# A change to a kernel

A Trainium2 kernel in raw Bass. Each change is traced through the code before it is run; then its result is given, and at the end why.

## The inputs

From the reference program:

~~~python
D_MODEL = 1024
BATCH = 1
SEQ = 256
DEPTH = 2
F32 = jnp.float32
RMS_EPS = 1e-6
NEG = -1e30
N_ATTN_HEADS = 8
ATTN_HEAD_DIM = 64
ATTN_WIDTH = N_ATTN_HEADS * ATTN_HEAD_DIM
REL_BUCKETS = 32
REL_MAX_DIST = 1024
SSD_HEADS = 24
SSD_HEAD_DIM = 64
SSD_INNER = SSD_HEADS * SSD_HEAD_DIM
SSD_GROUPS = 4
SSD_STATE = 128
SSD_CONV = 4
SSD_CHUNK = 128
SSD_XBC = SSD_INNER + 2 * SSD_GROUPS * SSD_STATE
SWA_KV_HEADS = 2
SWA_WINDOW = 128
SWA_BLOCK = 128
GDN_HEADS = 12
GDN_HEAD_DIM = 128
GDN_INNER = GDN_HEADS * GDN_HEAD_DIM
GDN_CONV = 4
GDN_CHUNK = 64
MOBA_BLOCK = 256
MOBA_TOPK = 3
MOBA_QBLOCK = 128
FFN_DIM = 2816
FFN_CONV = 3
MIX_WIDTH = SSD_INNER + ATTN_WIDTH
AB_SIZES = (SSD_INNER, SSD_XBC, SSD_HEADS, ATTN_WIDTH, SWA_KV_HEADS * ATTN_HEAD_DIM, SWA_KV_HEADS * ATTN_HEAD_DIM)
AB_COLS = sum(AB_SIZES)
AB_SPLITS = tuple(int(v) for v in np.cumsum(AB_SIZES)[:-1])
CD_COLS = sum(CD_SIZES)
CD_SPLITS = tuple(int(v) for v in np.cumsum(CD_SIZES)[:-1])
~~~

The reference program's inputs, by name, type and shape:

~~~text
x: float32 [1, 256, 1024]
c: float32 [1, 1024]
rel_bias: float32 [32, 8]
norm_w: float32 [2, 4, 1024]
ada_w: float32 [2, 1024, 6144]
ada_b: float32 [2, 6144]
ab_w_in: float32 [1, 1024, 4888]
ab_w_out: float32 [1, 2048, 1024]
ssd_conv_w: float32 [1, 4, 2560]
ssd_conv_b: float32 [1, 2560]
ssd_dt_bias: float32 [1, 24]
ssd_a_log: float32 [1, 24]
ssd_d: float32 [1, 24]
ssd_norm_w: float32 [1, 1536]
swa_sinks: float32 [1, 8]
cd_w_in: float32 [1, 1024, 7704]
cd_w_out: float32 [1, 2048, 1024]
gdn_conv_w: float32 [1, 4, 4608]
gdn_dt_bias: float32 [1, 12]
gdn_a_log: float32 [1, 12]
gdn_norm_w: float32 [1, 128]
ffn_w_up: float32 [2, 1024, 5632]
ffn_conv_w: float32 [2, 3, 5632]
ffn_conv_b: float32 [2, 5632]
ffn_w_down: float32 [2, 2816, 1024]
~~~

## The kernel

This version passes the check below. Parts that the changes do not touch are left out, as marked.

~~~python
from contextlib import ExitStack
import numpy as np
import concourse.bass as bass
from concourse import mybir
F32 = mybir.dt.float32
F32R = mybir.dt.float32r
ACT = mybir.ActivationFunctionType
ALU = mybir.AluOpType
AX = mybir.AxisListType
ds = bass.ds
P = 128
D_MODEL, SEQ = 1024, 256
# ... lines 13 to 17 left out
GH, GD, GC = 12, 128, 64
# ... lines 19 to 44 left out
PRM_G = -(-PRM_COLS // P)
ROW = {"dt_bias0": 0, "a_log0": 24, "d": 48, "sinks": 72, "dt_bias1": 80, "a_log1": 92}
ROW_COLS = 104
LEVELS = 6
CST, CST_COLS = {}, 0
for _name, _n in (("ident", 128), ("ident_wrap", 64), ("eps", 2), ("ones", 128), ("triu", 128), ("triu_chunk", 128), ("same_chunk", 128),
                  ("keep", 128), ("keep_chunk", 64), ("level", LEVELS * 64),
                  ("ident_chunk", 64), ("pick", 255)):
# ... lines 53 to 55 left out
def constants():
    c = np.zeros((P, CST_COLS), np.float32)
    p, f = np.arange(P)[:, None], np.arange(P)[None, :]
    put = lambda name, v: c.__setitem__((slice(None), slice(CST[name], CST[name] + v.shape[1])), v)
    put("ident", np.eye(P))
# ... lines 61 to 63 left out
    put("triu_chunk", (p <= f) & (p // GC == f // GC))
    put("same_chunk", p // GC == f // GC)
    put("keep", np.where(f >= p, -NEG, NEG))
    s, t = p % GC, np.arange(GC)[None, :]
    put("keep_chunk", np.where(t >= s, -NEG, NEG))
    for lv in range(LEVELS):
        b = 1 << lv
        m = (s // (2 * b) == t // (2 * b)) & (s // b % 2 == 0) & (t // b % 2 == 1)
        c[:, CST["level"] + lv * GC:CST["level"] + (lv + 1) * GC] = m
    put("ident_chunk", s == t)
# ... lines 74 to 87 left out
def build(nc, w_dram, ada_dram, x_dram, prm_dram, row_dram, cst_dram, bucket_dram, rel_dram, scratch, out_dram):
    with ExitStack() as ctx:
        sem = lambda name: ctx.enter_context(nc.semaphore(name))
        cursor = [-(-nc.sbuf_base // 32) * 32]
        def sb(name, shape, dt=F32, at=None):
            size = int(np.prod(shape[1:])) * 4
            off = cursor[0] if at is None else at
            t = nc.alloc_sbuf_tensor_at(name, [P] + list(shape[1:]), dt, offset=off)
# ... lines 96 to 102 left out
        KB = 1024
# ... lines 104 to 148 left out
        rel = sb("rel", [P, 8], at=arena + 20 * KB + PRM_G * 512)
# ... lines 150 to 171 left out
        NS = NB * GH
        v_tok = sb("v_tok", [P, NB, GH, GD], at=arena + 48 * KB)
        k_tok = sb("k_tok", [P, NB, GH, GD], at=arena + 36 * KB)
        attn_t = sb("attn_t", [P, NS, GC], at=arena + 60 * KB)
        state = sb("state", [P, GH, GD], at=arena + 72 * KB)
        dec = sb("dec", [P, NS, GC], at=at_lo + 12 * KB)
        sys_t = sb("sys_t", [P, NS, GC], at=arena + 72 * KB)
        inv = sb("inv", [P, NS, GC], at=at_hi + 12 * KB)
        step_y = sb("step_y", [P, NS, GC], at=at_hi)
        inv_t = sb("inv_t", [P, NS, GC], at=at_lo + 12 * KB)
        off = sb("off", [P, NS, GC], at=arena + 66 * KB)
        egc = sb("egc", [P, NS, P], at=extra)
        q_sq = sb("q_sq", [P, 3, 2, SEQ], at=at_hi + 8 * KB)
        k_junk = sb("k_junk", [P, 4, GD], at=at_hi)
        resid = sb("resid", [P, 2, 2, 4, GD], at=at_hi)
        v_new = sb("v_new", [P, 2, 3, 4, GD], at=at_lo)
        o_tok = sb("o_tok", [P, NB, GH, GD], at=extra)
        o_sq = sb("o_sq", [P, 3, 4, GD], at=at_hi + 8 * KB)
        o_t = sb("o_t", [P, 3, 4, P], at=arena)
        PB = [ctx.enter_context(nc.psum_tensor(f"proj{i}", [P, 512], F32)) for i in range(4)]
        AB = [ctx.enter_context(nc.psum_tensor(f"acc{i}", [P, 512], F32)) for i in range(4)]
        BANKS = PB + AB
        ada_ps = AB[3]
        def C(name, a=0, n=None, p0=0, p1=P):
            n = n or 128
            return cst[p0:p1, CST[name] + a:CST[name] + a + n]
        EPS = cst[:, CST["eps"]:CST["eps"] + 1]
        acc = lambda k: AB[k // 2][:, (k % 2) * SEQ:(k % 2 + 1) * SEQ]
        y_bank = lambda a, b: AB[2 * b + a]
        tile_at = lambda k: 18 + k if k < 4 else k - 4
        in_landed = [sem(f"in_landed{i}") for i in range(6)]
        ada_early = sem("ada_early")
        ada_mids, ada_late = sem("ada_mids"), sem("ada_late")
        bias_vec_stored, hankel_landed, out_stored = sem("bias_vec_stored"), sem("hankel_landed"), sem("out_stored")
        w_landed = [sem(f"w_landed{i}") for i in range(4)]
        ada_landed = [sem(f"ada_landed{i}") for i in range(8)]
        w_rounded, w_split, w_used = sem("w_rounded"), sem("w_split"), sem("w_used")
# ... lines 209 to 215 stand in the diff
            sem(n) for n in ("y_first", "y_sqd", "y_part", "y_root", "y_scaled", "x_ready"))
        x_sq, x_part, x_root, x_diag, x_turned, h_plain, h_scaled, h_rounded, h_ready = (
            sem(n) for n in ("x_sq", "x_part", "x_root", "x_diag", "x_turned", "h_plain", "h_scaled", "h_rounded", "h_ready"))
        z_silu = sem("z_silu")
        dt_read, conv_first, conv_taps, conv_done = (sem(n) for n in ("dt_read", "conv_first", "conv_taps", "conv_done"))
        copied = sem("copied")
        dt_copied, dt_turned, v0_copied, v0_turned = (sem(n) for n in ("dt_copied", "dt_turned", "v0_copied", "v0_turned"))
        up_first, up_taps, gelu_done, prod_done, g_rounded, g_ready = (
            sem(n) for n in ("up_first", "up_taps", "gelu_done", "prod_done", "g_rounded", "g_ready"))
        s_scored, s_biased, s_max, s_exp, s_norm = (sem(n) for n in ("s_scored", "s_biased", "s_max", "s_exp", "s_norm"))
        s_turned, s_copied, s_out, s_rounded, s_ready = (
            sem(n) for n in ("s_turned", "s_copied", "s_out", "s_rounded", "s_ready"))
        gate_abs, gate_exp, gate_ln, gate_ready = (sem(n) for n in ("gate_abs", "gate_exp", "gate_ln", "gate_ready"))
        d_item_mm, d_item, d_cum_mm, d_cum, d_tail, d_xd = (sem(n) for n in ("ssd_item_mm", "ssd_item", "ssd_cum_mm", "ssd_cum", "ssd_tail", "ssd_xd"))
        d_stepped = sem("ssd_stepped")
        d_decay_mm, d_masked, d_diff, d_shifted, d_decay, d_mmat, d_y_mm, d_y = (
            sem(n) for n in ("ssd_decay_mm", "ssd_masked", "ssd_diff", "ssd_shifted", "ssd_decay", "ssd_mmat", "ssd_y_mm", "ssd_y"))
        d_gated, d_sq, d_sum, d_root, d_inv, d_spread, d_mix, d_rounded, mix_ready = (
            sem(n) for n in ("ssd_gated", "ssd_sq", "ssd_sum", "ssd_root", "ssd_inv", "ssd_spread", "ssd_mix", "ssd_rounded", "mix_ready"))
        q_sqd, q_summed, q_read, k_sqd, k_root, k_scaled = (
            sem(n) for n in ("q_sqd", "q_summed", "q_read", "k_sqd", "k_root", "k_scaled"))
        v_turned, v_copied, k_turned, k_copied = (sem(n) for n in ("v_turned", "v_copied", "k_turned", "k_copied"))
        g_cum_mm, g_cum, g_tail, g_tot = (sem(n) for n in ("gdn_cum_mm", "gdn_cum", "gdn_tail", "gdn_total"))
        g_decay_mm, g_diff, g_decay, g_gram_mm, g_gram = (
            sem(n) for n in ("gdn_decay_mm", "gdn_diff", "gdn_decay", "gdn_gram_mm", "gdn_gram"))
# ... lines 241 to 246 stand in the diff
        zeroed, resid_zeroed = sem("zeroed"), sem("resid_zeroed")
        o_sqd, o_root, o_scaled, o_turned, o_mixed, o_rounded = (
            sem(n) for n in ("o_sqd", "o_root", "o_scaled", "o_turned", "o_mixed", "o_rounded"))
        o_split = sem("o_split")
        freed = {}
        totals = {}
        for name, (n0, cnt) in PARTS.items():
            key = {"dt": (dt_read, 1), "conv": (conv_taps, 3), "up": (up_taps, 2)}.get(name[:-1], (copied, 1))
            if name[:-1] in ("out", "down"):
                continue
            for n in range(n0, n0 + cnt):
                at = totals.get(name[:-1] if key[1] > 1 else str(key[0]), 0) + key[1]
                totals[name[:-1] if key[1] > 1 else str(key[0])] = at
                freed[n] = (key[0], at, key[1])
        def bank_id(n):
            name = next(q for q, (n0, cnt) in PARTS.items() if n0 <= n < n0 + cnt)
            if name == "z1":
                return 6 if n >= PARTS["z1"][0] + 4 else 1
            return n % 4 if name[:-1] in ("dt", "conv", "up") else n % 2
        banks = {n: BANKS[bank_id(n)] for n in freed}
        before = {n: max((m for m in freed if m < n and bank_id(m) == bank_id(n)), default=None) for n in freed}
        def units(e, name, step):
            cnt = PARTS[name][1]
            for k in range(min(4, cnt)):
                step(k, 0, k)
# ... lines 272 to 296 left out
        def S(name, a=0, n=48, p0=0, p1=P):
# ... lines 298 to 302 left out
        def bc(ap, *shape):
            return ap.broadcast_to(list(shape))
# ... lines 305 to 332 left out
        row_half = lambda c: slice(c % 2 * GC, c % 2 * GC + GC)
        DIFF_ON_DVE = (2, 5, 8, 11)
        SCAN = [(c, g) for c in range(SEQ // GC) for g in range(GH // 4)]
        block = ctx.enter_context(nc.Block())
        @block.sync
        def _(sp):
# ... lines 339 to 370 left out
            sp.dma_start(rel[0:32, :], rel_dram).then_inc(in_landed[4], 16)
# ... lines 372 to 400 left out
            sp.wait_ge(s_ready, 4)
# ... lines 402 to 445 left out
            for q, (b, c) in enumerate(((0, slice(0, D_MODEL)), (1, slice(0, 512)), (1, slice(512, D_MODEL)))):
# ... lines 447 to 450 left out
        def _(pe):
            def mm(out, a, b, start=True, stop=True):
                return pe.matmul(out, a, b, start=start, stop=stop, skip_group_check=True)
            def ada_quad(i):
# ... lines 455 to 466 left out
                for k in range(8):
                    if i == 3 and k == 4:
                        landed()
                    for j in range(4):
                        last = mm(quad_rows(i)[32 * j:32 * j + 32, :], bc(c_cols[:, k:k + 1], P, 32), ada_slots(4 * i + j)[0][:, 0, k],
                                  k == 0, k == 7)
                last.then_inc(ada_rows_mm, 1)
            def ada_turn(i):
                pe.wait_ge(ada_copied, i + 1)
                mm(PB[3][:, 4 * i:4 * i + 4], ada_rows[:, i % 2], cst[:, CST["ident"]:CST["ident"] + P:32]).then_inc(ada_added, 4)
            def ada_sums(m, bank):
                p = ada_group(m)
                pe.wait_ge(ada_terms, 8 * p + 8)
                for q in range(len(ADA_GROUPS[p])):
                    last = mm(bank[:, m + q:m + q + 1], ada_buffer(p)[:, q], C("ones", 0, 1))
# ... lines 482 to 510 left out
            def turn_dt(layer):
                bank = banks[PARTS[f"dt{layer}"][0]]
                pe.wait_ge(dt_copied, layer + 1)
                for b in range(NB):
                    last = mm(bank[:, SEQ + 24 * b:SEQ + 24 * b + 24], dt_rows[:, b * P:b * P + P], C("ident", 0, 24))
# ... lines 516 to 558 left out
            def accumulate(post, some):
                name = POSTS[post]
                n0, cnt = PARTS[name]
                def products(k, a, b):
                    s, t = tile_at(k) if cnt == MIX_T else k, slice(b * P, b * P + P)
# ... lines 564 to 598 left out
            def spread_gain(post):
                layer, which = post // 2, 2 * (post % 2) + 1
                pe.wait_ge(gain_made, 4 * layer + which + 1)
                for k in range(DT):
                    last = mm(G_BANKS[post][k // 4][:, (k % 4) * P:(k % 4) * P + P], bc(gain[:, layer, which, k:k + 1], P, P), C("ident"))
# ... lines 604 to 611 left out
            def column_sums(out, tile, col, start, stop):
                for b in range(NB):
                    last = mm(out[:, 0:P], tile[:, b * P:b * P + P], C("pick", P - 1 - col - b), start and b == 0, stop)
                return last
            def spread_rows(out, cols):
                for b in range(NB):
                    last = mm(out[:, b * P:b * P + P], bc(cols[:, b:b + 1], P, P), C("ident"))
                return last
            def keep_busy(post, name, count):
# ... lines 621 to 624 left out
                for _ in range(count):
                    mm(banks[n][:, :], C("ident"), cst[:, 0:512])
            def attention(layer):
# ... lines 628 to 632 left out
                for h in range(AH):
# ... lines 634 to 639 left out
                    if layer == 0 and h == 2:
                        pe.wait_ge(v0_copied, 1)
                        for b in range(NB):
                            last = pe.transpose(banks[PARTS["v0"][0]][:, SEQ + b * P:SEQ + b * P + P], v_rows[:, b * P:b * P + P], C("ident"))
# ... lines 644 to 651 left out
                else:
# ... lines 653 to 657 left out
                    pe.wait_ge(g_gram, 2)
                pe.wait_ge(copied, last_copy[f"v{layer}"])
                def values(t):
                    pe.wait_ge(s_copied, n8 + 2 * t + 2)
                    if t >= 2:
                        pe.wait_ge(s_ready, 4 * layer + t - 1)
# ... lines 664 to 671 left out
                for h in range(AH):
# ... lines 673 to 675 left out
                    for b in range(3):
                        last = pe.transpose(AB[h % 3][:, b * P:b * P + P], scores[:, h, b * P:b * P + P], C("ident"))
                    last.then_inc(s_turned, 1)
                    if layer and h == 1:
                        pe.wait_ge(g_gram, 3)
                    if h in (2, 4, 6):
                        values(h // 2 - 1)
                    if layer and h == 1:
                        pe.wait_ge(g_gram, 4)
# ... lines 685 to 693 left out
                pe.wait_ge(s_ready, 4 * (layer + 1))
            def ssd_outputs(n):
# ... lines 696 to 699 left out
                for q in range(4):
                    h = h0 + q
                    p0 = SSD_P * (h % 2)
                    o, f = Y_BANK[n % 3][p0:p0 + SSD_P, (q // 2) * P:(q // 2 + 1) * P], slice(SSD_P * h, SSD_P * h + SSD_P)
# ... lines 704 to 707 left out
            def ssd():
# ... lines 709 to 713 left out
                for m in range(7):
                    bank = item(m)
                    for q in range(4):
                        t, b = 4 * (m % 3) + q, m // 3
                        src = conv0[:, t, b * P:b * P + P] if m < 6 else conv0[:, 12 + q, 0:P]
                        last = pe.transpose(bank[:, q * P:q * P + P], src, C("ident"))
                    last.then_inc(d_item_mm, 1)
                ada_quad(8)
                for b in range(NB):
                    bank = item(7 + b)
                    for g in range(SSD_G):
                        t = slice(b * P, b * P + P)
# ... lines 726 to 728 left out
                for b in range(NB):
                    mm(PB[2][:, 24 * b:24 * b + 24], C("triu"), S("da", 24 * b, 24))
                mm(PB[2][:, 48:72], C("ones"), S("da", 0, 24)).then_inc(d_cum_mm, 1)
# ... lines 732 to 738 left out
                def decay_rows(n):
# ... lines 740 to 742 left out
                    for q in range(4):
                        col = S("da", 24 * b + h0 + q, 1)
                        last = mm(AB[n % 2][:, q * P:q * P + P], bc(col, P, P), C("triu"))
# ... lines 746 to 760 left out
                def group_sums(g):
                    pe.wait_ge(d_sq, g + 1)
                    for k in range(3):
                        for q in range(4):
                            last = mm(PB[2][32 * q:32 * q + 32, 64 * g:64 * g + 64], C("ones", 0, 32), y_sq[:, g, k, 64 * q:64 * q + 64],
# ... lines 766 to 774 left out
                for half in range(2):
                    for q in range(4):
                        out = PB[half][:, :].rearrange("p (g t) -> p g t", g=2)[:, :, 64 * q:64 * q + 64]
                        last = mm(out, bc(C("ident", 32 * q, 1), P, P), group_inv[:, P * half:P * half + P].rearrange("p (g t) -> p g t", g=2))
                    last.then_inc(d_spread, 1)
                accumulate(0, (3,))
            def stacks(out, a, b, m):
                for q in range(8):
                    for j in range(2):
                        r = row_half(j)
                        last = mm(out[r, q * GC:q * GC + GC], a[r, 8 * m + q], b[r, 8 * m + q] if b is not None else C("ident_chunk", 0, GC, r.start, r.stop))
                return last
            def query_lengths(n):
                pe.wait_ge(q_sqd, n + 1)
                for e in range(2):
                    for b in range(NB):
                        col = 96 + b * GH + 2 * n + e
                        for j in range(2):
                            t = slice(b * P + (1 - j) * GC, b * P + (2 - j) * GC)
                            last = mm(PB[3][row_half(j), col:col + 1], q_sq[:, n % 3, e, t], C("ones", 0, 1))
                last.then_inc(q_summed, 1)
            def turn_keys(n):
# ... lines 797 to 800 left out
                for q in range(4):
                    b, h = (4 * n + q) // GH, (4 * n + q) % GH
                    last = pe.transpose(AB[n % 4][:, q * P:q * P + P], conv1[:, 12 + h, b * P:b * P + P], C("ident"))
                last.then_inc(k_turned, 1)
            def turn_values(n):
# ... lines 806 to 810 left out
                for q in range(4):
                    b, h = (4 * n + q) // GH, (4 * n + q) % GH
                    last = pe.transpose(AB[(n + 2) % 4][:, q * P:q * P + P], conv1[:, 24 + h, b * P:b * P + P], C("ident"))
                last.then_inc(v_turned, 1)
            def decay_sums():
                pe.wait_ge(gate_ready, 2)
                either = [bc(C("same_chunk", j * GC, 1), P, P) for j in range(2)]
                for q, summed in enumerate([C("triu_chunk"), C("same_chunk")] + either):
                    last = mm(PB[2][:, 24 * q:24 * q + 24], summed, S("da", 0, 24))
                last.then_inc(g_cum_mm, 1)
            def decays(n):
# ... lines 822 to 825 left out
                for q in range(4):
                    last = mm(AB[n % 4][:, q * P:q * P + P], bc(S("da", 4 * n + q, 1), P, P), C("triu_chunk"))
                last.then_inc(g_decay_mm, 1)
            def gram(m):
                for w, rhs in ((0, 12), (1, 0)):
                    for q in range(8):
                        b, h = (8 * m + q) // GH, (8 * m + q) % GH
                        for j in range(2):
                            t = slice(b * P + j * GC, b * P + j * GC + GC)
                            last = mm(GRAM_BANK[2 * m + w][j * GC:j * GC + GC, q * GC:q * GC + GC], conv1[:, 12 + h, t],
                                      conv1[:, rhs + h, t])
                    last.then_inc(g_gram_mm, 1)
            def gdn():
                pe.wait_ge(g_gram, 6)
                for lv in range(LEVELS):
                    for m in range(3):
                        if lv:
                            pe.wait_ge(i_off, 3 * lv + m + 1)
                            pe.wait_ge(i_inv, 3 * (lv - 1) + m + 1)
                        else:
                            pe.wait_ge(i_off, m + 1)
                        stacks(BANKS[m], off, inv if lv else None, m).then_inc(i_y_mm, 1)
                    if not lv:
                        continue
                    for m in range(3):
                        at = 3 * (lv - 1) + m + 1
# ... lines 852 to 854 left out
                        if lv < LEVELS - 1:
                            stacks(BANKS[3 + m], inv_t, step_y, m).then_inc(i_z_mm, 1)
                        stacks(BANKS[m], step_y, inv_t, m).then_inc(i_zt_mm, 1)
                pe.wait_ge(i_inv, 3 * LEVELS)
                pe.wait_ge(g_scaled, 4)
                def states(n):
# ... lines 861 to 868 left out
                    for q in range(4):
                        h = 4 * g + q
                        last = mm(BANKS[0][row_half(c), q * GD:q * GD + GD], conv1[:, 12 + h, c * GC:c * GC + GC], state[:, h])
                        mm(SCAN_O[n % 3][row_half(c + 1), q * GD:q * GD + GD], conv1[:, h, c * GC:c * GC + GC], state[:, h], q == 0, False)
                    last.then_inc(c_ks_mm, 1)
                def update(n):
# ... lines 875 to 880 left out
                    for q in range(4):
                        for e in range(2):
                            last = mm(BANKS[6 + n % 2][row_half(e), q * GD:q * GD + GD], k_tok[:, c // 2, 4 * g + q, e * GC:e * GC + GC], v_new[:, c % 2, g, q])
                    last.then_inc(c_u_mm, 1)
                def solve_and_read(n, m):
# ... lines 886 to 892 left out
                    for q in range(4):
                        if n < len(SCAN):
                            h = 4 * g + q
                            rows_ = slice(0, P) if n else row_half(c)
                            last = mm(BANKS[2 + n % 2][row_half(c), q * GD:q * GD + GD], inv_t[rows_, c // 2 * GH + h], resid[rows_, c % 2, n % 2, q])
                            if q == 3:
                                last.then_inc(c_tr_mm, 1)
                        if m >= 0:
                            c_, g_ = SCAN[m]
                            h = 4 * g_ + q
                            last = mm(SCAN_O[m % 3][row_half(c_ + 1), q * GD:q * GD + GD], attn_t[:, c_ // 2 * GH + h],
                                      v_new[:, c_ % 2, g_, q], not c_, True)
# ... lines 905 to 909 left out
                        states(n)
                    if n >= 2:
                        update(n - 2)
                    if n >= 1:
                        solve_and_read(n - 1, n - 2)
                pe.wait_ge(c_o, 12)
                for n, (g, b) in enumerate(OUT_STEPS):
                    if n % 2 == 0:
                        accumulate(2, (n // 2,))
                    pe.wait_ge(o_scaled, n + 1)
                    if n >= 3:
                        pe.wait_ge(o_mixed, n - 2)
                    for q in range(4):
                        last = mm(PB[1 + n % 3][:, q * P:q * P + P], o_tok[:, b, 4 * g + q], C("ident", GC, P))
                    last.then_inc(o_turned, 1)
                accumulate(2, (3,))
            pe.wait_ge(in_landed[0], 16)
            pe.wait_ge(in_landed[1], 16)
            for g in range(PRM_G):
                last = pe.transpose(PB[g // 4][:, (g % 4) * P:(g % 4 + 1) * P], prm_rows[:, g, :], C("ident"))
            last.then_inc(prm_turned, 1)
            pe.wait_ge(c_ready, 1)
            for i in range(4):
                ada_quad(i)
                if i:
# ... lines 935 to 941 stand in the diff
                if i == 1:
                    pe.wait_ge(vec_copied, 1)
                if i in (1, 2):
                    turn_x(0, i - 1, range(4))
            ada_turn(3)
            project_first(PARTS["dt0"][0], 0)
            project("conv0")
            pe.wait_ge(in_landed[5], 16)
            project("q0")
            project("k0")
            project("v0")
            attention(0)
            ssd()
            accumulate(0, range(4, MIX_T))
            keep_busy(0, "up0", 4)
            turn_x(1, 0, range(4))
            turn_x(1, 1, (0, 1))
            project_first(PARTS["up0"][0], 1)
            project("up0", done=2)
            accumulate(1, range(FT))
            keep_busy(1, "dt1", 4)
            turn_x(2, 0, range(4))
            turn_x(2, 1, (0, 1))
            project_first(PARTS["dt1"][0], 2)
            project("conv1", done=1)
# ... lines 967 to 1004 left out
        def _(act):
# ... lines 1006 to 1291 left out
            def gdn():
                flat = lambda ap: ap.rearrange("p a b -> p (a b)")
                for lv in range(1, LEVELS):
                    for m in range(3):
                        s8 = slice(8 * m, 8 * m + 8)
                        act.wait_ge(i_y_mm, 3 * lv + m + 1)
                        act.activation(flat(step_y[:, s8]), BANKS[m][:, :], ACT.Copy).then_inc(i_y, 1)
                        if 3 * (lv - 1) + m + 4 < ZT:
                            stream("z1", z_to_silu, some=(3 * (lv - 1) + m + 4,))
# ... lines 1301 to 1372 left out
            act.wait_ge(prm_ready, 1)
            act.activation(c_cols[:, :], prm[:, PRM["c"]:PRM["c"] + 8], ACT.Silu).then_inc(c_ready, 1)
# ... lines 1375 to 1393 left out
        def _(dve):
# ... lines 1395 to 1401 left out
            def split_half(n, a, i=0):
# ... lines 1403 to 1406 left out
                dve.tensor_tensor(lo, src, hi.bitcast(F32), ALU.subtract).then_inc(w_split, 1)
            def ada_term(m, k, i=0):
# ... lines 1409 to 1411 left out
                if k == 0:
# ... lines 1413 to 1416 left out
                    dve.tensor_scalar(dst, w, c_, None, ALU.mult).then_inc(ada_terms, 1)
                else:
                    dve.wait_ge(ada_terms, 8 * p + k + 8 * i)
                    dve.scalar_tensor_tensor(dst, w, c_, dst, ALU.mult, ALU.add).then_inc(ada_terms, 1)
# ... lines 1421 to 1465 left out
            def taps(dst, w, ps, width, done, base, between):
                for s in range(1, width):
# ... lines 1468 to 1471 left out
                    dve.scalar_tensor_tensor(dst(slice(s, SEQ)), ps(slice(0, SEQ - s)), w(width - 1 - s), dst(slice(s, SEQ)),
                                             ALU.mult, ALU.add).then_inc(done, 1)
            def read_dt(layer):
# ... lines 1475 to 1480 left out
                b_ = bc(rows[:, r0:r0 + heads].rearrange("p (a b) -> p a b", a=1), P, 2, heads)
# ... lines 1482 to 1493 left out
            def up(layer):
                base = 2 * FT * layer
                def work(k, i, j, ps, halves):
# ... lines 1497 to 1502 left out
                    if half:
# ... lines 1504 to 1506 left out
                        dve.tensor_tensor(prod[:, s], yg[:, s], y, ALU.mult).then_inc(prod_done, 1)
                def after(k, i, j):
                    if j % 2:
                        pair = 2 * i + j // 2
                        dve.wait_ge(g_rounded, FT * layer + pair + 1)
                        dve.tensor_tensor(a_lo[:, ds(pair, 1), :], prod[:, j // 2 % 2:j // 2 % 2 + 1],
                                          a_hi[:, ds(pair, 1), :].bitcast(F32), ALU.subtract).then_inc(g_ready, 1)
# ... lines 1514 to 1518 left out
            def make_gain(layer, which, mods_at):
# ... lines 1520 to 1524 left out
                if which % 2 == 0:
                    link(dve.scalar_tensor_tensor(g, m, 1.0, w, ALU.add, ALU.mult))
                else:
                    link(dve.tensor_tensor(g, m, w, ALU.mult))
# ... lines 1529 to 1537 left out
            def post_norm(post):
                def scaled(a, b):
                    dve.tensor_tensor(yn[:, b, a], y_bank(a, b)[:, :], G_ROWS[post][:, a], ALU.mult).then_inc(y_scaled, 1)
                def add(b):
# ... lines 1542 to 1544 left out
                    for c in (slice(0, D_MODEL),) if b == 0 else (slice(0, 512), slice(512, D_MODEL)):
                        dve.scalar_tensor_tensor(x[:, b, c], yn[:, b].rearrange("p a c -> p (a c)")[:, c], M("y_inv", b, 1), x[:, b, c],
                                                 ALU.mult, ALU.add).then_inc(x_ready, 1)
# ... lines 1548 to 1557 left out
                if post < 3:
                    unit_x(post + 1, 0)
                    dve.wait_ge(x_ready, 3 * post + 3)
                    dve.tensor_tensor_reduce(x_junk[:, 1, 512:D_MODEL], x[:, 1, 512:D_MODEL], x[:, 1, 512:D_MODEL], 1.0 / D_MODEL, EPS_COL,
                                             ALU.mult, ALU.add, M("x_part", 0, 1)).then_inc(x_part, 1)
            def unit_x(norm, b):
                dve.wait_ge(x_root, 2 * norm + b + 1)
                link(dve.reciprocal(M("x_inv", b, 1), M("x_rms", b, 1)))
                dve.tensor_scalar(diag[:, b], C("ident"), M("x_inv", b, 1), None, ALU.mult).then_inc(x_diag, 1)
            def pre_norm(norm, first_unit):
# ... lines 1568 to 1572 left out
                def plain(k):
                    dve.wait_ge(x_turned, 4 * norm + k // 2 + 1)
                    dve.tensor_scalar(yr[:, k], acc(k), gain[:, layer, 2 * which, k:k + 1], mods[:, layer, 3 * which, k:k + 1],
                                      ALU.mult, ALU.add).then_inc(h_scaled, 1)
                def rest(k):
# ... lines 1578 to 1582 left out
                    dve.tensor_tensor(h_lo[:, k], yr[:, k], h_hi[:, k].bitcast(F32), ALU.subtract).then_inc(h_ready, 1)
# ... lines 1584 to 1588 left out
            def attention(layer):
# ... lines 1590 to 1592 left out
                for h in range(AH):
# ... lines 1594 to 1598 left out
                    if layer and h % 4 == 3:
                        dve.wait_ge(s_biased, 2 * (n8 + h + 1))
                        dve.tensor_scalar(heads(S("neg_max", 0, 16), h // 4), heads(S("max", 0, 16), h // 4), -1.0, None, ALU.mult).then_inc(s_max, 1)
                dve.wait_ge(s_biased, 2 * (n8 + AH))
                sink = bc(rows[:, ROW["sinks"]:ROW["sinks"] + 8].rearrange("p (a b) -> p a b", a=1), P, 2, 8)
                two = lambda t: S(t, 0, 16).rearrange("p (a b) -> p a b", a=2)
                if layer == 0:
                    link(dve.tensor_tensor(two("max"), two("max"), sink, ALU.max))
                    dve.tensor_tensor(two("sink_exp"), sink, two("max"), ALU.subtract)
                if layer == 0:
                    dve.tensor_scalar(S("neg_max", 0, 16), S("max", 0, 16), -1.0, None, ALU.mult).then_inc(s_max, 1)
# ... lines 1610 to 1618 left out
                for h in range(AH):
# ... lines 1620 to 1624 left out
                    dve.tensor_scalar(scores[:, h, 0:SEQ], scores[:, h, 0:SEQ], S("inv_sum", h, 1), None, ALU.mult)
                    dve.tensor_scalar(scores[:, h, SEQ:384], scores[:, h, SEQ:384], S("inv_sum", 8 + h, 1), None, ALU.mult).then_inc(s_norm, 1)
# ... lines 1627 to 1630 left out
                for t in range(4):
# ... lines 1632 to 1634 left out
                    dve.tensor_tensor(a_lo[:, 18 + t], O_BANK[t % 2][:, 0:SEQ], a_hi[:, 18 + t].bitcast(F32), ALU.subtract).then_inc(s_ready, 1)
                    if layer == 0 and t < 2:
                        stream("z0", some=(2 + t,))
            def gates(layer):
                n, heads = (48, SSD_H) if layer == 0 else (24, GH)
                link(dve.scalar_tensor_tensor(S("abs", 0, n), S("dtx", 0, n), -1.0, S("dtx", 0, n), ALU.mult, ALU.max))
# ... lines 1641 to 1647 left out
                link(dve.tensor_tensor(S("um", 0, n), S("e", 0, n), S("um", 0, n), ALU.subtract))
# ... lines 1649 to 1651 left out
                link(dve.tensor_tensor(S("um", 0, n), S("um", 0, n), S("ur", 0, n), ALU.mult))
# ... lines 1653 to 1656 left out
                a_ = bc(S("a", 0, heads).rearrange("p (a b) -> p a b", a=1), P, 2, heads)
                dve.scalar_tensor_tensor(two("da"), two("dt"), -1.0, a_, ALU.mult, ALU.mult).then_inc(gate_ready, 1)
            def ssd():
# ... lines 1660 to 1662 left out
                for half in range(2):
                    r = slice(half * 64, half * 64 + 64)
                    link(dve.tensor_copy(S("d", 0, 12, half * 64, half * 64 + 64), rows[r, ROW["d"] + half:ROW["d"] + 24:2]))
                for b in range(NB):
                    heads = xs_tok[:, b].rearrange("p (h d) -> p h d", h=24)
                    dve.wait_ge(d_item, 3 * b + 3)
                    dve.tensor_tensor(heads, heads, bc(S("dt", 24 * b, 24).rearrange("p (h d) -> p h d", d=1), P, 24, 64),
                                      ALU.mult).then_inc(d_stepped, 1)
                dve.wait_ge(d_cum_mm, 1)
                link(dve.tensor_copy(S("cum", 0, 48), PB[2][:, 0:48]))
                dve.tensor_tensor(S("tail", 0, 24), PB[2][:, 48:72], S("cum", 0, 24), ALU.subtract).then_inc(d_cum, 1)
                dve.wait_ge(d_tail, 1)
                dve.wait_ge(d_stepped, 1)
                dve.tensor_tensor(xd[:, :].rearrange("p (h d) -> p h d", h=24), xs_tok[:, 0].rearrange("p (h d) -> p h d", h=24),
                                  bc(S("tail", 0, 24).rearrange("p (h d) -> p h d", d=1), P, 24, 64), ALU.mult).then_inc(d_xd, 1)
                dve.wait_ge(d_item, 9)
                stream("z0", some=(4,))
                def diff(n):
# ... lines 1681 to 1684 left out
                    for q in range(4):
                        last = dve.tensor_scalar(lmat[:, n % 2, q], AB[n % 2][:, q * P:q * P + P], S("cum", 24 * b + h0 + q, 1), 0.0,
                                                 ALU.subtract, ALU.min)
                    last.then_inc(d_diff, 1)
                def weights(n):
# ... lines 1690 to 1693 left out
                    for g in range(h0 // HPG, (h0 + 3) // HPG + 1):
                        q = slice(max(HPG * g - h0, 0), min(HPG * g + HPG - h0, 4))
                        one = (P, q.stop - q.start, P)
                        if b:
                            dve.tensor_tensor(cexp[:, n % 2, q], cexp[:, n % 2, q], bc(conv0[:, 16 + g:17 + g, P:2 * P], *one), ALU.mult)
                        last = dve.tensor_tensor(mmat[:, n % 2, q], lmat[:, n % 2, q], bc(cb[:, b, g:g + 1], *one), ALU.mult)
                    last.then_inc(d_mmat, 1)
                def outputs(n):
                    b, t0 = n // 6, 2 * (n % 6)
                    dve.wait_ge(d_y_mm, n + 1)
                    for q in range(2):
                        c = slice(b * P, b * P + P)
                        last = dve.scalar_tensor_tensor(y_ssd[:, t0 + q, c], conv0[:, t0 + q, c], S("d", t0 + q, 1),
                                                        Y_BANK[n % 3][:, q * P:q * P + P], ALU.mult, ALU.add)
                    last.then_inc(d_y, 1)
                def gate(g):
                    t = slice(3 * g, 3 * g + 3)
                    dve.wait_ge(z_silu, g + 1)
                    dve.wait_ge(d_y, (8, 12, 12, 12)[g])
                    dve.tensor_tensor(y_ssd[:, t], y_ssd[:, t], zs[:, t], ALU.mult).then_inc(d_gated, 1)
                for b in range(NB):
                    dve.tensor_tensor(cb[:, b], cb[:, b], bc(one(C("triu")), P, SSD_G, P), ALU.mult).then_inc(d_masked, 1)
# ... lines 1716 to 1734 left out
                for g in range(SSD_G):
                    dve.wait_ge(d_spread, g // 2 + 1)
                    for k in range(3 * g, 3 * g + 3):
                        last = dve.scalar_tensor_tensor(y_mix[:, k], y_ssd[:, k], prm[:, PRM["ssd_norm"] + k:PRM["ssd_norm"] + k + 1],
                                                        PB[g // 2][:, (g % 2) * SEQ:(g % 2 + 1) * SEQ], ALU.mult, ALU.mult)
# ... lines 1740 to 1742 left out
            def mix_rest(g):
                dve.wait_ge(d_rounded, g + 1)
                for k in range(3 * g, 3 * g + 3):
                    dve.tensor_tensor(a_lo[:, k], y_mix[:, k], a_hi[:, k].bitcast(F32), ALU.subtract).then_inc(mix_ready, 1)
            stack = lambda ap, n: bc(ap.rearrange("p (s d) -> p s d", d=1), ap.shape[0], ap.shape[1], n)
            three = lambda bank: bank[:, :].rearrange("p (a d) -> p a d", a=8)
            def decay_sums():
# ... lines 1750 to 1753 left out
                dve.tensor_tensor(S("tail", 0, 24), PB[2][:, 24:48], S("cum", 0, 24), ALU.subtract).then_inc(g_cum, 1)
            def keys(n):
                dve.wait_ge(g_tail, 1)
                dve.wait_ge(k_sqd, 4 * n + 4)
                b, h = 4 * n // GH, 4 * n % GH
                dve.tensor_tensor(k_tok[:, b, h:h + 4], AB[n % 4][:, :].rearrange("p (a d) -> p a d", a=4),
                                  stack(S("tail", 4 * n, 4), GD), ALU.mult).then_inc(k_copied, 1)
            def scaled_beta():
                dve.wait_ge(k_sqd, 24)
                link(dve.tensor_scalar(S("k_inv", 0, 24), S("k_sum", 0, 24), EPS_COL, None, ALU.add))
                link(dve.reciprocal(S("k_inv", 0, 24), S("k_inv", 0, 24)))
                link(dve.tensor_tensor(S("beta", 0, 24), S("beta", 0, 24), S("k_inv", 0, 24), ALU.mult))
            def value_tiles(n):
                dve.wait_ge(k_root, 1)
                dve.wait_ge(v_turned, n + 1)
                b, h = 4 * n // GH, 4 * n % GH
                dve.tensor_tensor(v_tok[:, b, h:h + 4], AB[(n + 2) % 4][:, :].rearrange("p (a d) -> p a d", a=4),
                                  stack(S("k_len", 4 * n, 4), GD), ALU.mult).then_inc(v_copied, 1)
            def decays(n):
                keep = bc(C("keep_chunk", 0, GC).rearrange("p (a d) -> p a d", a=1), P, 4, GC)
                dve.wait_ge(g_decay_mm, n + 1)
                ps = AB[n % 4][:, :].rearrange("p (a d) -> p a d", a=4)
                for j in range(2):
                    r = slice(j * GC, j * GC + GC)
                    last = dve.tensor_tensor(dec[r, 4 * n:4 * n + 4], ps[r, :, r], stack(S("cum", 4 * n, 4, r.start, r.stop), GC), ALU.subtract)
                link(last)
                dve.tensor_tensor(dec[:, 4 * n:4 * n + 4], dec[:, 4 * n:4 * n + 4], keep, ALU.min).then_inc(g_diff, 1)
# ... lines 1781 to 1792 stand in the diff
                link(dve.tensor_tensor(sys_t[:, s8], three(GRAM_BANK[2 * m]), dec[:, s8], ALU.mult))
                link(dve.tensor_tensor(sys_t[:, s8], sys_t[:, s8], stack(S("beta", 8 * m, 8), GC), ALU.mult))
# ... lines 1795 to 1803 stand in the diff
                    t = conv1[:, first:first + GH, b * P:b * P + P]
                    dve.tensor_tensor(t, t, egc[:, b * GH:b * GH + GH], ALU.mult).then_inc(g_scaled, 1)
                for lv in range(LEVELS):
                    if lv == 0:
# ... lines 1808 to 1818 stand in the diff
                            dve.wait_ge(i_inv, 3 * (lv - 1) + m + 1)
                            if lv < LEVELS - 1:
                                dve.wait_ge(i_z_mm, 3 * (lv - 1) + m + 1)
                                dve.tensor_tensor(inv[:, s8], inv[:, s8], three(BANKS[3 + m]), ALU.subtract)
                            dve.wait_ge(i_zt_mm, 3 * (lv - 1) + m + 1)
                            dve.tensor_tensor(inv_t[:, s8], inv_t[:, s8], three(BANKS[m]), ALU.subtract).then_inc(i_inv, 1)
                            if 3 * (lv - 1) + m + 4 < ZT:
                                stream("z1", some=(3 * (lv - 1) + m + 4,))
                        if lv < LEVELS - 1:
                            scale_chunks(12 * (lv % 2), (lv - 1) // 2)
                def residual(n):
                    c, g = SCAN[n]
                    b, r = c // 2, slice((c % 2) * GC, (c % 2) * GC + GC)
                    if c == 0:
                        if n >= 2:
                            dve.wait_ge(c_tr_mm, n - 1)
                        dve.tensor_copy(resid[r, 0, n % 2], v_tok[r, b, 4 * g:4 * g + 4]).then_inc(c_resid, 1)
                    else:
                        dve.wait_ge(c_ks_mm, n - 2)
                        dve.tensor_tensor(resid[r, c % 2, n % 2], v_tok[r, b, 4 * g:4 * g + 4],
                                          BANKS[0][r, :].rearrange("p (a d) -> p a d", a=4), ALU.subtract).then_inc(c_resid, 1)
                def values(n):
                    c, g = SCAN[n]
                    b, r = c // 2, slice((c % 2) * GC, (c % 2) * GC + GC)
                    dve.wait_ge(c_tr_mm, n + 1)
                    dve.tensor_tensor(v_new[r, c % 2, g], BANKS[2 + n % 2][r, :].rearrange("p (a d) -> p a d", a=4),
                                      stack(S("beta", b * GH + 4 * g, 4, r.start, r.stop), GD), ALU.mult).then_inc(c_vnew, 1)
                def states(n):
# ... lines 1847 to 1854 left out
                    for q in range(4):
                        h = 4 * g + q
                        last = dve.scalar_tensor_tensor(state[:, h], state[:, h], S(f"tot{j}", b * GH + h, 1),
                                                        BANKS[6 + n % 2][:, q * GD:q * GD + GD], ALU.mult, ALU.add)
                    last.then_inc(c_state, 1)
                dve.wait_ge(g_tot, 2)
                dve.wait_ge(zeroed, 1)
# ... lines 1862 to 1868 left out
                def o_rest(n):
                    g, b = OUT_STEPS[n]
                    dve.wait_ge(o_rounded, n + 1)
                    t = slice(b * P, b * P + P)
                    dve.tensor_tensor(a_lo[:, 4 * g:4 * g + 4, t], o_t[:, n % 3], a_hi[:, 4 * g:4 * g + 4, t].bitcast(F32),
                                      ALU.subtract).then_inc(o_split, 1)
# ... lines 1875 to 1877 left out
                def scale(n):
                    g, b = OUT_STEPS[n]
                    o = o_tok[:, b, 4 * g:4 * g + 4]
                    dve.tensor_tensor(o, o, stack(S("o_inv", b * GH + 4 * g, 4), GD), ALU.mult).then_inc(o_scaled, 1)
                dve.wait_ge(o_sqd, 48)
                dve.scalar_tensor_tensor(S("o_rms", 0, 24), S("o_rms", 0, 24), 1.0 / GD, S("o_eps", 0, 24), ALU.mult, ALU.add).then_inc(o_ms, 1)
# ... lines 1884 to 1890 left out
                for n, (g, b) in enumerate(OUT_STEPS):
# ... lines 1892 to 1898 left out
                    dve.scalar_tensor_tensor(o_t[:, n % 3], PB[1 + n % 3][:, :].rearrange("p (a t) -> p a t", a=4),
                                             prm[:, PRM["gdn_norm"]:PRM["gdn_norm"] + 1],
                                             zs1[:, 4 * g:4 * g + 4, b * P:b * P + P], ALU.mult, ALU.mult).then_inc(o_mixed, 1)
# ... lines 1902 to 1904 left out
            def mixer(layer):
# ... lines 1906 to 1921 left out
                        stream("k1", some=(k,))
                        if k == 0:
                            keys(4)
                            keys(5)
                        else:
                            if k == 1:
                                scaled_beta()
                            value_tiles(2 * k - 2)
                            value_tiles(2 * k - 1)
                    for k in range(3):
                        decays(2 * k)
                        decays(2 * k + 1)
                        stream("v1", some=(k,))
                    read_mods(72, 80, PB[3])
                    query_lengths()
                else:
                    stream("k0")
                if layer == 0:
                    stream("v0")
                    attention(0)
                    ssd()
                    read_mods(16, 52, PB[3])
                    for which_ in range(1, 4):
                        make_gain(0, which_, 2)
                else:
# ... lines 1947 to 1953 stand in the diff
            dve.wait_ge(c_ready, 1)
            dve.wait_ge(vec_mm, 1)
            for v in range(2):
                last = dve.tensor_copy(bias_vec[0:AH, v], (PB[0], AB[0])[v][0:AH, 0:384])
            last.then_inc(vec_copied, 1)
            unit_x(0, 0)
            unit_x(0, 1)
            read_mods(0, 16, PB[3])
            make_gain(0, 0, 1)
            split_half(0, 0)
            split_half(0, 1)
            pre_norm(0, PARTS["dt0"][0])
            split_half(1, 0)
            split_half(1, 1)
            mixer(0)
            post_norm(0)
            pre_norm(1, PARTS["up0"][0])
            up(0)
            stream("down0")
            post_norm(1)
            pre_norm(2, PARTS["dt1"][0])
            mixer(1)
            post_norm(2)
            pre_norm(3, PARTS["up1"][0])
            up(1)
            stream("down1")
# ... lines 1980 to 1987 stand in the diff
                if j:
                    pool.wait_ge(resid_zeroed, 1)
                pool.memset(resid[row_half(1 - j), j], 0.0).then_inc(resid_zeroed, 1)
def unit_columns(w, first, count, width=P):
    v = w[:, first:first + count * width].reshape(8, P, count, width)
    return v.transpose(1, 2, 0, 3).reshape(P, count, 8 * P)
def unit_rows(w):
    return w.reshape(-1, P, D_MODEL).transpose(1, 0, 2)
def unit_wide(w, first):
    return w[:, first:first + 512].reshape(4, 2, P, 512).transpose(2, 0, 1, 3).reshape(P, 4, 8 * P)
def kernel(**inputs):
    import concourse.bacc as bacc
    from concourse.bass_utils import run_bass_kernel_spmd
    v = {k: np.asarray(a) for k, a in inputs.items()}
    zeros = np.zeros((D_MODEL, P - 24), np.float32)
    def out_units(w):
        return unit_rows(np.concatenate([w[12 * P:], w[:12 * P]]))
    def mixer_units(w, n_z, n_conv, n_att, gates_at, z_at, conv_at, att_at, wide):
        gates = np.concatenate([w[:, gates_at:gates_at + 24], zeros], axis=1)
        return ([unit_columns(gates, 0, 1), unit_columns(w, conv_at, n_conv), unit_columns(w, att_at, n_att)]
                + ([unit_wide(w, wide)] if wide else []) + [unit_columns(w, z_at, n_z)])
    def ffn_units(layer):
        w = v["ffn_w_up"][layer]
        both = np.stack([unit_columns(w, 0, FT), unit_columns(w, FT * P, FT)], axis=2)
        return [both.reshape(P, 2 * FT, 8 * P), unit_rows(v["ffn_w_down"][layer])]
# ... lines 2013 to 2036 left out
~~~

## The check

Each version is built for the chip and then run in the instruction-level simulator with its race detector on. The run must end, and the outputs must be finite and agree with the reference within bounds. A version can fail by a data race, a semaphore race, a deadlock, NaN or inf, wrong values, a read of memory that it has not written, or a refusal by the build. The simulator fills memory that was never written with NaN and refuses most reads of bytes that still belong to an earlier tile. The race detector takes semaphore waits and drains, with what follows from them, as order. Queue order serves between TensorE's matmuls and transposes, except in the row-tile case below; on another engine it does not order a compute instruction's write after an earlier compute instruction's read, whatever the distance. It also counts as data races, when nothing orders them, two engines on one PSUM bank and 32-partition quadrant, reads included; two matmuls from different row tiles of one tiling mode into one bank and quadrant; and two Pool instructions in which different Q7 cores both read or both write the same 16 partitions, the cores being counted from each operand's start partition. A wait on an engine's compute instruction covers its earlier compute instructions. Most reads of SBUF or PSUM bytes last written under another tensor's name are refused, padding included.

## Change 1, to the kernel above

~~~diff
--- before.py
+++ after.py
@@ -209,7 +209,7 @@
         ada_rows_mm, ada_copied = sem("ada_rows_mm"), sem("ada_copied")
         ada_terms, ada_added, mods_read = sem("ada_terms"), sem("ada_added"), sem("mods_read")
         act_step, dve_step = sem("act_step"), sem("dve_step")
-        rel_ones, prm_turned, prm_ready, c_ready = (sem(n) for n in ("rel_ones", "prm_turned", "prm_ready", "c_ready"))
+        prm_turned, prm_ready, c_ready = (sem(n) for n in ("prm_turned", "prm_ready", "c_ready"))
         vec_mm, vec_copied = sem("vec_mm"), sem("vec_copied")
         gain_made, g_spread, g_copied = (sem(n) for n in ("gain_made", "g_spread", "g_copied"))
         y_first, y_sqd, y_part, y_root, y_scaled, x_ready = (
@@ -241,6 +241,7 @@
         i_off, i_y_mm, i_y, i_z_mm, i_zt_mm, i_inv = (
             sem(n) for n in ("inv_off", "inv_y_mm", "inv_y", "inv_z_mm", "inv_zt_mm", "inv_done"))
         g_scaled = sem("gdn_scaled")
+        i_first = sem("inv_first")
         c_ks_mm, c_resid, c_tr_mm, c_vnew, c_o_mm, c_o, c_u_mm, c_state = (
             sem(n) for n in ("scan_ks_mm", "scan_resid", "scan_tr_mm", "scan_vnew", "scan_o_mm", "scan_o", "scan_u_mm", "scan_state"))
         o_ms = sem("o_ms")
@@ -935,7 +936,6 @@
                     ada_turn(i - 1)
                 if i == 0:
                     pe.wait_ge(in_landed[4], 32)
-                    pe.wait_ge(rel_ones, 1)
                     for v in range(2):
                         last = mm((PB[0], AB[0])[v][0:AH, 0:384], rel[0:33, :], bucket[0:33, v, :])
                     last.then_inc(vec_mm, 1)
@@ -1781,12 +1781,7 @@
             def query_lengths():
                 dve.wait_ge(q_summed, 6)
                 dve.tensor_scalar(S("o_eps", 0, 24), PB[3][:, 96:120], EPS_COL, EPS_COL * GD, ALU.add, ALU.mult).then_inc(q_read, 1)
-            def off_blocks(lv, m):
-                s8 = slice(8 * m, 8 * m + 8)
-                mask = bc(C("level", lv * GC, GC).rearrange("p (a d) -> p a d", a=1), P, 8, GC)
-                dve.tensor_tensor(off[:, s8], sys_t[:, s8], mask, ALU.mult).then_inc(i_off, 1)
             def systems(m):
-                ident = bc(C("ident_chunk", 0, GC).rearrange("p (a d) -> p a d", a=1), P, 8, GC)
                 s8 = slice(8 * m, 8 * m + 8)
                 dve.wait_ge(g_gram_mm, 2 * m + 1)
                 dve.wait_ge(g_decay, min(6, 2 * m + 2))
@@ -1795,9 +1790,6 @@
                 dve.sem_inc(g_gram, 1)
                 dve.wait_ge(g_gram_mm, 2 * m + 2)
                 dve.tensor_tensor(attn_t[:, s8], three(GRAM_BANK[2 * m + 1]), dec[:, s8], ALU.mult).then_inc(g_gram, 1)
-                off_blocks(0, m)
-                dve.wait_ge(i_off, m + 1)
-                dve.tensor_tensor(inv_t[:, s8], ident, off[:, s8], ALU.subtract)
             def gdn():
                 ident = bc(C("ident_chunk", 0, GC).rearrange("p (a d) -> p a d", a=1), P, 8, GC)
                 def scale_chunks(first, b):
@@ -1808,11 +1800,8 @@
                         for m in range(3):
                             s8 = slice(8 * m, 8 * m + 8)
                             dve.wait_ge(i_y_mm, m + 1)
+                            dve.wait_ge(i_first, m + 1)
                             dve.tensor_tensor(inv[:, s8], ident, three(BANKS[m]), ALU.subtract).then_inc(i_inv, 1)
-                    if lv < LEVELS - 1:
-                        for m in range(3):
-                            dve.wait_ge(i_y_mm, 3 * lv + m + 1)
-                            off_blocks(lv + 1, m)
                     if lv:
                         for m in range(3):
                             s8 = slice(8 * m, 8 * m + 8)
@@ -1947,7 +1936,7 @@
                     attention(1)
                     gdn()
                 stream(f"out{layer}", some=range(2 if layer else 6, MIX_T))
-            dve.memset(rel[32:33, :], 1.0).then_inc(rel_ones, 1)
+            dve.memset(rel[32:33, :], 1.0)
             dve.wait_ge(prm_turned, 1)
             dve.tensor_copy(prm[:, 0:512], PB[0][:, :])
             dve.tensor_copy(prm[:, 512:PRM_G * P], PB[1][:, 0:PRM_G * P - 512]).then_inc(prm_ready, 1)
@@ -1980,8 +1969,24 @@
             post_norm(3)
         @block.gpsimd
         def _(pool):
-            pool.wait_ge(s_ready, 8)
-            pool.memset(v_new[:, :, :, :, :], 0.0).then_inc(zeroed, 1)
+            def off_blocks(lv, m):
+                s8 = slice(8 * m, 8 * m + 8)
+                mask = bc(C("level", lv * GC, GC).rearrange("p (a d) -> p a d", a=1), P, 8, GC)
+                pool.tensor_tensor(off[:, s8], sys_t[:, s8], mask, ALU.mult).then_inc(i_off, 1)
+            ident = bc(C("ident_chunk", 0, GC).rearrange("p (a d) -> p a d", a=1), P, 8, GC)
+            for m in range(3):
+                s8 = slice(8 * m, 8 * m + 8)
+                pool.wait_ge(g_gram, 2 * m + 1)
+                off_blocks(0, m)
+                pool.wait_ge(i_off, m + 1)
+                pool.tensor_tensor(inv_t[:, s8], ident, off[:, s8], ALU.subtract).then_inc(i_first, 1)
+            for lv in range(1, LEVELS):
+                for m in range(3):
+                    pool.wait_ge(i_y_mm, 3 * (lv - 1) + m + 1)
+                    off_blocks(lv, m)
+                if lv == 2:
+                    pool.wait_ge(s_ready, 8)
+                    pool.memset(v_new[:, :, :, :, :], 0.0).then_inc(zeroed, 1)
             pool.wait_ge(i_zt_mm, 3 * (LEVELS - 1))
             pool.wait_ge(zeroed, 1)
             for j in range(2):
~~~

### Trace

1. The hunks in order.
 - `rel_ones` is dropped from the semaphore list.
 - `i_first` (`inv_first`) is added.
 - PE loses `pe.wait_ge(rel_ones, 1)` before the matmuls that read `rel[0:33, :]`.
 - DVE loses `off_blocks` and, in `systems(m)`, the level-0 off block, the `i_off` wait and the write of `inv_t[:, s8]`.
 - DVE `gdn()` gains `wait_ge(i_first, m + 1)` at level 0 and loses the off blocks of levels 1 to 5.
 - The memset of `rel[32:33]` loses its increment.
 - Pool gains all off blocks (`off`, `sys_t`, `cst`), the first `inv_t`, and `i_off` and `i_first` increments. The `v_new` memset moves behind the level-2 off blocks.

2. `rel_ones`: can PE read row 32 before the memset? DVE issues `dve.memset(rel[32:33, :], 1.0)`, then later the copy with `.then_inc(prm_ready, 1)`. ACT runs `act.wait_ge(prm_ready, 1)` and its Silu increments `c_ready`. PE runs `pe.wait_ge(c_ready, 1)` before the `for i in range(4)` loop containing the `rel` matmuls. The check says that a wait on an engine's compute instruction covers its earlier compute instructions, so memset → `prm_ready` → `c_ready` → matmul is ordered. Rows 0 to 31 still have `in_landed[4]` at 32. Closed by the `c_ready` wait.

3. Legality on Pool. `off`, `sys_t`, `inv_t` and `cst` are SBUF, and no PSUM operand moved to Pool. Both new operations are two-input elementwise float32 over 128 partitions and 8 × 64 = 512 elements. Each Q7 core handles its own 16 partitions, with every operand starting at partition 0. The read of `off` after its write also has `pool.wait_ge(i_off, m + 1)`. Nothing is wrong there.

4. `sys_t` for Pool. For m = 0, DVE runs the two `link(...)` multiplies into `sys_t[:, 0:8]`, then `dve.sem_inc(g_gram, 1)`, giving 1. The body of `link` is left out, but PE's scheme already takes this count as a completion point. The `attn_t` multiply then brings `g_gram` to 2. For m = 1 the counts are 3 and 4, for m = 2 they are 5 and 6. Pool's waits are 1, 3 and 5, so each comes after the matching `sys_t` slice. The read of `sys_t` has its order.

5. Addresses, taken from the `sb` calls. NS = 2 × 12 = 24, so a `[P, NS, GC]` float32 tensor has 24 × 64 × 4 = 6144 bytes per partition.
 - `attn_t`: arena + 60 KB to 66 KB.
 - `off`: arena + 66 KB to 72 KB.
 - `sys_t`: arena + 72 KB to 78 KB, the same bytes as `state`.
 - `dec`: `at=at_lo + 12 * KB`.
 - `inv_t`: `at=at_lo + 12 * KB`.
 So `inv_t[:, s8]` and `dec[:, s8]` are exactly the same 2048 bytes per partition for each m.

6. Who reads `dec[:, s8]` last, and is it before Pool's `inv_t` write? In `systems(0)` the DVE order is: `sys_t` from `dec[:, 0:8]`; beta; `sem_inc(g_gram)` → 1; `dve.wait_ge(g_gram_mm, 2)`; `dve.tensor_tensor(attn_t[:, s8], three(GRAM_BANK[1]), dec[:, s8], ALU.mult).then_inc(g_gram, 1)` → 2. The final read of `dec[:, 0:8]` therefore completes with `g_gram` = 2.
 Pool for m = 0: `pool.wait_ge(g_gram, 1)`, off block, `pool.wait_ge(i_off, 1)`, then `inv_t[:, 0:8]`. Its only cross-engine wait is satisfied at 1. `i_off` is now incremented by Pool alone, so it carries nothing about DVE's later instruction.

7. Could another path order them? Pool's first `i_y_mm` wait comes after all three `inv_t` writes, and `s_ready` only in the lv == 2 pass. In the other direction, DVE's `attn_t` multiply waits only on `g_gram_mm`, which PE raises after gram matmuls; nothing from Pool is in it. For m = 1, Pool waits for 3, which covers the m = 0 multiply of `attn_t` but not the m = 1 one, finishing at 4. For m = 2, Pool waits for 5 and the read finishes at 6. All three passes have Pool writing bytes that DVE reads with no order. Before the change, the `inv_t` write stood on DVE behind `off_blocks(0, m)` and a wait on `i_off`, which covered the earlier `attn_t` multiply. That wait has gone along with the block.

8. What would the timing do? Pool spends a whole two-input operation first, so DVE's multiply may well read good data. The values could survive, but the detector asks for order, not luck. If PE were slow over `g_gram_mm` = 2m + 2, DVE would read bytes named `inv_t`; that is schedule dependent.

9. Remaining levels. At lv = 1, m = 0, Pool waits `i_y_mm` ≥ 1, the count of the PE stack that read `off[:, 0:8]`, and overwrites `off` at `i_off` = 4, which is PE's wait 3·1 + 0 + 1. A middle trip lv = 3, m = 1 waits 8 and yields `i_off` = 11, PE's number. The last, lv = 5, m = 2, waits 15 and yields 18. These agree.

10. `i_first`: Pool gives 1, 2, 3; DVE waits m + 1 before incrementing `i_inv`. PE's later use of `inv_t` as an operand follows `i_inv`, so the first `inv_t` reaches PE and DVE in order. `sys_t` against `state`: Pool's last `sys_t` read gives `i_off` = 18, PE waits for it before the final stacks, and the closing `i_inv` wait follows. The `state` first write is in left-out lines, but the chain reaches DVE through `i_zt_mm`.

11. Deadlock: Pool's `s_ready` 8 needs `attention(1)`. DVE finishes that before `gdn()`, and PE's waits there are on `g_gram`, not on Pool. `zeroed` is raised after the level-2 off blocks, whose `i_y_mm` counts up to 6 need only earlier levels. No cycle is seen.

12. Weighing: steps 2, 4, 9, 10 and 11 close. Steps 6 and 7 leave DVE's read of `dec[:, s8]` and Pool's write of `inv_t[:, s8]` on shared bytes unordered for every m, on every schedule. The forecast is a data race in SBUF, first at m = 0.

Verdict before the run: it fails with a data race (chance of passing: 4 in 100).

### Result

The version failed with a data race.

~~~text
RaceCondition: Single-core race (core 0)
WRITE(inv_t_122) without proper synchronization with prior op READ(dec_118) which is DVE instruction #1065, but this WRITE is only synchronized with DVE instructions through #1064.
Prior Instruction I-10868 : DVE TensorTensor wait:S[gdn_gram_mm]>=2 out=[dt.float32@attn_t_116_set:[[1536, 128], [1, 512]]] in=[dt.float32@acc1_set:[[512, 128], [1, 512]], dt.float32@dec_118_set:[[1536, 128], [1, 512]]] op=AluOpType.mult  update:S[gdn_gram]++1
Current Instruction I-11796 :  PL TensorTensor wait:S[inv_off]>=1 out=[dt.float32@inv_t_122_set:[[1536, 128], [1, 512]]] in=[dt.float32@cst_55_set+1282:[[1601, 128], [0, 8], [1, 64]], dt.float32@off_123_set:[[1536, 128], [1, 512]]] op=AluOpType.subtract  update:S[inv_first]++1
~~~

## Trying a fix

Step 6 found it: I-11796 writes `inv_t_122` over `dec_118`, read by I-10868, DVE #1065; `g_gram` 1 reaches only #1064. Pool needs 2m+2 before writing. Likewise, nothing orders Pool's last `inv_t` read of `off` before its level-1 rewrite: `i_first` 3 supplies that.

~~~diff
--- before.py
+++ after.py
@@ -1980,5 +1980,7 @@
                 off_blocks(0, m)
                 pool.wait_ge(i_off, m + 1)
+                pool.wait_ge(g_gram, 2 * m + 2)
                 pool.tensor_tensor(inv_t[:, s8], ident, off[:, s8], ALU.subtract).then_inc(i_first, 1)
+            pool.wait_ge(i_first, 3)
             for lv in range(1, LEVELS):
                 for m in range(3):
~~~

Counts 2, 4 and 6 come from the `attn_t` multiplies, the last reads of each `dec` slice, so all three writes become ordered. `i_first` reaches 3 on Pool itself, and `g_gram` 6 needs nothing from Pool, so no deadlock appears. `off` and level-0 products stay on their counts. What remains is a fault in left-out lines, such as an order that the removed DVE `i_off` waits supplied. A pass is likely. Chance of passing: 82 in 100.

The patched version passed the check.

The pass confirms that the two waits together satisfy the check; it does not show that `pool.wait_ge(i_first, 3)` was needed, and the patched version was not run on a chip. The patch cures the fault. It gives up the overlap of each first `inv_t` write with the `attn_t` multiply of its m. The second wait could stand later, before the level-1 block of m = 2.

## Why change 1 failed

The check asks for order, through semaphore waits or drains and what follows from them, between overlapping accesses on two engines when one of them writes.

A chip could be harmed. The Trainium skill's architecture page says that engines run in parallel and synchronise only through semaphores. If PE is slow with the second gram product, Pool overwrites `dec` before DVE reads it, and `attn_t` is wrong. No chip run shows this.

The trace in hindsight. The forecast was right: step 5 found the shared address and step 6 the early count.

Step 12, "steps 2, 4, 9, 10 and 11 close", is false for 9. Step 9 compared Pool's `off` writes only with PE's reads. Pool's own subtract also reads `off[:, s8]`, and `i_y_mm` >= m + 1 follows only `i_off` >= m + 1, not that subtract. For m = 0 and 1 Pool's later waits for `i_off` at 2 and 3 cover the subtract, because those increments come from Pool instructions behind it. Nothing covers the subtract of m = 2, so the level-1 write of `off[:, 16:24]` is unordered after a Pool read, likely a second race for the checker. No run tested that alone; in the patched version `pool.wait_ge(i_first, 3)` closes it. All operands of both instructions start at partition 0, and the Trainium skill's GPSIMD page has each core start an instruction only after its share of the one before, so harm on a chip from this second race is not shown.

Step 4 rested on the left-out body of `link`.

To carry over. When a write into aliased bytes moves to another engine, find the last accesses under the older name and check that the awaited count covers them, by their own increment or by one ordered after them, not by one issued just before. Check also the new engine's own earlier reads of each buffer that it rewrites.
